# A change to a kernel

A Trainium2 kernel in Tile. Each change is traced through the code before it is run; then its result is given, and at the end why.

## The inputs

From the reference program:

~~~python
D_MODEL = 1024
BATCH = 1
SEQ = 512
DEPTH = 1
CHUNK = 64
N_HEADS = 16
N_KV_HEADS = 4
HEAD_DIM = 64
WINDOW = 128
WINDOW_CHUNKS = WINDOW // CHUNK
N_BUCKETS = 32
MAX_DISTANCE = 128
LRU_WIDTH = D_MODEL
LRU_BLOCKS = 16
LRU_BLOCK = LRU_WIDTH // LRU_BLOCKS
CONV_WIDTH = 4
LRU_C = 8.0
D_FF = 2816
RMS_EPS = 1e-6
Q_W = N_HEADS * HEAD_DIM
KV_W = N_KV_HEADS * HEAD_DIM
IN_W = Q_W + 2 * KV_W + 2 * LRU_WIDTH
N_BRANCHES = 2
NEG_INF = -1e30
kernel_name = "hybrid_rglru_swa_sink_macaron"
_drawn_inputs = setup_inputs
def setup_inputs(seed: int = 0) -> dict:
    key = jax.random.key(seed)
    ks = jax.random.split(key, 32)
    f32 = jnp.float32
    L, D = DEPTH, D_MODEL
    def nrm(k, shape, scale):
        return jax.random.normal(k, shape, f32) * scale
    def gain(k):
        return 1.0 + 0.05 * jax.random.normal(k, (L, D), f32)
    a0 = jax.random.uniform(ks[10], (L, LRU_WIDTH), f32, 0.9, 0.999)
    return {
        "x": jax.random.normal(ks[0], (BATCH, SEQ, D), f32),
        "ffn1_pre_g": gain(ks[1]),
        "ffn1_w1": nrm(ks[2], (L, D, D_FF), D ** -0.5),
        "ffn1_w3": nrm(ks[3], (L, D, D_FF), D ** -0.5),
        "ffn1_w2": nrm(ks[4], (L, D_FF, D), D_FF ** -0.5),
        "ffn1_post_g": gain(ks[5]),
        "mix_pre_g": gain(ks[6]),
        "w_in": nrm(ks[7], (L, D, IN_W), D ** -0.5),
        "conv_w": nrm(ks[8], (L, CONV_WIDTH, LRU_WIDTH), CONV_WIDTH ** -0.5),
        "conv_b": nrm(ks[9], (L, LRU_WIDTH), 0.02),
        "rg_a_w": nrm(ks[11], (L, LRU_BLOCKS, LRU_BLOCK, LRU_BLOCK), LRU_BLOCK ** -0.5),
        "rg_a_b": nrm(ks[12], (L, LRU_WIDTH), 0.1),
        "rg_x_w": nrm(ks[13], (L, LRU_BLOCKS, LRU_BLOCK, LRU_BLOCK), LRU_BLOCK ** -0.5),
        "rg_x_b": nrm(ks[14], (L, LRU_WIDTH), 0.1),
        "lru_lambda": jnp.log(a0) - jnp.log1p(-a0),
        "w_lru_out": nrm(ks[15], (L, LRU_WIDTH, D), LRU_WIDTH ** -0.5),
        "attn_sinks": nrm(ks[16], (L, N_HEADS), 0.5),
        "rel_bias": nrm(ks[17], (N_BUCKETS, N_HEADS), 0.5),
        "w_attn_out": nrm(ks[18], (L, Q_W, D), Q_W ** -0.5),
        "w_gate": nrm(ks[19], (L, D, N_BRANCHES * D), D ** -0.5),
        "b_gate": nrm(ks[20], (L, N_BRANCHES * D), 0.1),
        "w_o": nrm(ks[21], (L, D, D), D ** -0.5),
        "mix_post_g": gain(ks[22]),
        "ffn2_pre_g": gain(ks[23]),
        "ffn2_w1": nrm(ks[24], (L, D, D_FF), D ** -0.5),
        "ffn2_w3": nrm(ks[25], (L, D, D_FF), D ** -0.5),
        "ffn2_w2": nrm(ks[26], (L, D_FF, D), D_FF ** -0.5),
        "ffn2_post_g": gain(ks[27]),
    }
def setup_inputs(seed=0):
    import zlib
    import numpy as np
    out = dict(_drawn_inputs(seed))
    spreads = {}
    factors = {'rg_a_b': 3.773, 'attn_sinks': 8.0, 'ffn2_post_g': 3.935}
    for name, (base, spread) in spreads.items():
        noise = np.random.default_rng([zlib.crc32(name.encode()), seed]).standard_normal(out[name].shape)
        drawn = base * np.exp(spread * noise) if base else spread * noise
        out[name] = __import__('jax').numpy.asarray(drawn.astype(out[name].dtype))
    for name, factor in factors.items():
        out[name] = (out[name] * factor).astype(out[name].dtype)
    return out
~~~

## The kernel

This version passes the check below. Parts that the changes do not touch are left out, as marked.

~~~python
from contextlib import ExitStack
import numpy as np
import concourse.bass as bass
import concourse.tile as tile
from concourse import mybir
from concourse._compat import with_exitstack
from concourse.masks import make_identity
F32 = mybir.dt.float32
F32R = mybir.dt.float32r
AF = mybir.ActivationFunctionType
ALU = mybir.AluOpType
P = 128
SEQ = 512
D = 1024
KT = D // P
D_FF = 2816
FT = D_FF // P
NT = SEQ // P
N_HEADS = 16
# ... lines 20 to 22 left out
EPS = 1e-6
# ... lines 24 to 40 left out
def hybrid_layer(ctx: ExitStack, tc: tile.TileContext, a: dict, out: bass.AP):
    nc = tc.nc
    act, dve, pool, pe, sp = nc.scalar, nc.vector, nc.gpsimd, nc.tensor, nc.sync
    cp = ctx.enter_context(tc.tile_pool(name="cp", bufs=1))
# ... lines 45 to 48 left out
    def slot(shape, dt=F32, name="s"):
        uid[0] += 1
        return sb.tile(shape, dt, tag="slot", name=f"{name}_{uid[0]}")
    def bank(name="ps"):
        uid[0] += 1
        return pp.tile([P, 512], F32, tag="ps", name=f"{name}_{uid[0]}")
    def small(w, name="m", bufs=4):
        uid[0] += 1
        return sm.tile([P, w], F32, tag=f"sm{w}", name=f"{name}_{uid[0]}", bufs={1: 11, 4: 12}.get(w, bufs))
    def f32(ap):
        return ap.bitcast(F32)
# ... lines 60 to 65 left out
    veps = cp.tile([P, NT], F32, name="veps")
    cp.tile([P, 168], F32, name="gap")
    sm.tile([P, 240], F32, name="gap2", bufs=1)
    uT = cp.tile([P, 2, KT, SEQ], F32R, name="uT")
    h = {}
    h_scr = tc.dram_tile([NT, P, D], F32, name="h_scr")
    def h_load(src):
        for t in range(NT):
# ... lines 74 to 81 stand in the diff
            order.extend([(na, i), (nb, i)])
        for i in range(n, FT, 2):
# ... lines 84 to 90 stand in the diff
    order += [("wq", 0), ("wq", 1)]
    paired.update(range(len(order), len(order) + 8))
    order += [("xg", i) for i in range(8)]
    att_units = [("wq", 2), ("lru", 0), ("wq", 3), ("lru", 1), ("wq", 4), ("wq", 5), ("lru", 2), ("lru", 3)]
    att_units += [("wq", 6), ("lru", 4), ("wq", 7), ("lru", 5), ("lru", 6), ("lru", 7)]
    att_units += [("wg", i) for i in range(8, WGP)]
    order += att_units
    paired.update(range(len(order), len(order) + 16 - WGP))
    order += [("wg", i) for i in range(WGP, 16)]
# ... lines 100 to 106 stand in the diff
    def dma_one(k):
        if k not in loaded:
            nm, i = order[k]
            raws[k] = slot([P, D], name=f"raw_{nm}{i}")
            sp.dma_start(out=raws[k], in_=a[nm][i * P : (i + 1) * P, :])
            loaded.add(k)
    def dma_to(n):
        while st["dma"] < min(n, len(order)):
            dma_one(st["dma"])
            st["dma"] += 1
    def split_dma(r, src, shape=(P, D), hi=None):
        lo = slot(list(shape), F32R, name="wlo")
        if hi is None:
            hi = slot(list(shape), F32R, name="whi")
            act.activation(hi, r, AF.Copy)
        act.activation(lo, r, AF.Copy, scale=-1.0)
        pool.dma_start(out=lo, in_=src, accum_op=ALU.add)
        return hi, lo
    def split_to(n):
        while st["split"] < min(n, len(order)) and st["split"] not in paired:
            k = st["split"]
            dma_to(k + 1)
            r = raws.pop(k)
            if order[k] in BY_DMA:
                nm, i = order[k]
                pairs[k] = split_dma(r, a[nm][i * P : (i + 1) * P, :])
            else:
                hi = slot([P, D], F32R, name="whi")
                lo = slot([P, D], F32R, name="wlo")
                if order[k] in BY_POOL:
                    pool.tensor_copy(hi, r)
                else:
                    act.activation(hi, r, AF.Copy)
                dve.tensor_tensor(out=lo, in0=r, in1=f32(hi), op=ALU.subtract)
                pairs[k] = (hi, lo)
            st["split"] += 1
    def get(nm, i, ahead=2, rawahead=3):
        k = st["get"]
        assert order[k] == (nm, i), (order[k], nm, i)
        dma_to(k + 1 + ahead)
        split_to(k + 1 + ahead)
        dma_to(st["split"] + rawahead)
        st["get"] += 1
        return pairs.pop(k)
    due = []
    now = [0]
    def later(n, fn, rank=1):
        uid[0] += 1
        due.append((now[0] + n, rank, uid[0], fn))
    def point(flush=False):
        now[0] += 1
        while True:
            first = min((d[0] for d in due), default=None)
            if first is None or (first > now[0] and not flush):
                return
            item = min(d for d in due if d[0] == first) if flush else min((d for d in due if d[0] <= now[0]), key=lambda d: d[1:])
            due.remove(item)
            item[3]()
    def split2(hi, lo, src):
        act.activation(hi, src, AF.Copy)
        dve.tensor_tensor(out=lo, in0=src, in1=f32(hi), op=ALU.subtract)
    def mm_feat(ps, w, c0=0, c1=SEQ, xh=None, xl=None, ks=range(KT)):
# ... lines 169 to 178 left out
    def unit(nm, i, **kw):
        w = get(nm, i)
        ps = bank("f")
        mm_feat(ps, w, **kw)
        return ps
    def mm_tok(acc, x, t, w, first, last, ns=(0, 1)):
        wh, wl = w
        c = slice(t * P, (t + 1) * P)
        for n in ns:
            s = slice(n * 512, (n + 1) * 512)
            pe.matmul(acc[n], x[:, 0, c], wh[:, s], start=first, stop=False)
            pe.matmul(acc[n], x[:, 0, c], wl[:, s], start=False, stop=False)
            pe.matmul(acc[n], x[:, 1, c], wh[:, s], start=False, stop=last)
    NEWT = -0.5 * D**0.5
    class Rstd2:
        def first(self, ss, eps=D * EPS):
            self.b, self.v, self.r, self.e, self.r2 = (small(1, x) for x in ("b", "v", "r", "e", "r2"))
            dve.tensor_scalar(out=self.b, in0=ss[:, 0:1], scalar1=eps, scalar2=None, op0=ALU.add)
        def root(self, ss):
            act.activation(self.r, ss[:, 1:2], AF.Abs_reciprocal_sqrt, bias=self.b)
            dve.tensor_scalar(out=self.v, in0=ss[:, 1:2], scalar1=self.b, scalar2=None, op0=ALU.add)
        def value(self):
            dve.tensor_scalar(out=self.e, in0=self.r, scalar1=self.v, scalar2=self.r, op0=ALU.mult, op1=ALU.mult)
            dve.tensor_scalar(out=self.r2, in0=self.e, scalar1=-3.0, scalar2=self.r, op0=ALU.add, op1=ALU.mult)
            return self.r2
    def rstd4(s4):
        v, r, e, r2 = (small(NT, x) for x in ("v", "r", "e", "r2"))
        dve.tensor_scalar(out=v, in0=s4, scalar1=D * EPS, scalar2=None, op0=ALU.add)
# ... lines 207 to 209 left out
        dve.scalar_tensor_tensor(out=r2, in0=e, scalar=-3.0, in1=r, op0=ALU.add, op1=ALU.mult)
        dve.tensor_scalar(out=veps, in0=v, scalar1=EPS, scalar2=None, op0=ALU.mult)
        return r2
    def bcast(name):
        t = slot([P, D], name=f"bc_{name}")
# ... lines 215 to 226 stand in the diff
            if n:
                rs.root(ss)
            else:
                rs.first(ss, eps)
        r = rs.value()
        if mid:
            mid()
        if last:
            cs = [slice(0, 512), slice(512, 768), slice(768, D)]
        for n, c in enumerate(cs):
# ... lines 237 to 243 stand in the diff
        rs = Rstd2()
        def half(n, c):
            act.activation(junk[:, c], h[t][:, c], AF.Square, accum_out=ss[:, n : n + 1])
# ... lines 247 to 253 stand in the diff
        rs.root(ss)
        r = rs.value()
        dve.scalar_tensor_tensor(out=hg[:, :512], in0=ht[:, :512], scalar=r, in1=gpre[:, :512], op0=ALU.mult, op1=ALU.mult)
        act.activation(hg[:, 512:], hg[:, 512:], AF.Copy, scale=r)
        return hg
    def transpose_mm(hg):
        banks = []
        for half in range(2):
            ps = bank("tr")
            for k in range(4):
                kk = half * 4 + k
                pe.transpose(ps[:, k * P : (k + 1) * P], hg[:, kk * P : (kk + 1) * P], ident)
            banks.append(ps)
        return banks
    def transpose_out(banks, t, xf=None, parts=(0, 1)):
        c = slice(t * P, (t + 1) * P)
        for half, ps in enumerate(banks):
            ks = slice(half * 4, half * 4 + 4)
            v = ps.rearrange("p (k c) -> p k c", k=4)
            if 0 in parts:
                act.activation(uT[:, 0, ks, c], v, AF.Copy)
            if 1 in parts:
                dve.tensor_tensor(out=uT[:, 1, ks, c], in0=v, in1=f32(uT[:, 0, ks, c]), op=ALU.subtract)
        if xf:
            transpose_xf(banks, t, xf)
    def transpose_xf(banks, t, xf, halves=(0, 1)):
        for half in halves:
# ... lines 281 to 287 stand in the diff
        def accs(t):
# ... lines 289 to 314 stand in the diff
        gpost = bcast(gpost_name)
        gpre = bcast(gpre_name) if gpre_name else None
        if gpre_name:
            pool.tensor_scalar(out=gpre, in0=gpre, scalar1=NEWT, scalar2=None, op0=ALU.mult)
        us, trs = {}, {}
        ep = lambda t: D * EPS if eps is None else eps[:, t : t + 1]
        split_to(st["get"] + len(first))
        dma_to(st["split"] + 2)
        for t in range(NT):
            for ns in ((0,), (1,)):
                for k in range(F, n):
                    mm_tok(accs(t), xs[k], t, w[k], k == 0, k == n - 1, ns)
            if not gpre_name:
# ... lines 328 to 334 stand in the diff
            if t >= 1:
# ... lines 336 to 342 stand in the diff
            return
        t = NT - 1
        ws, bs = [], []
        def start(ks=range(KT)):
            i = len(bs)
            ws.append(get(*first[i], ahead=len(first) - 1 - i, rawahead=2))
            bs.append(bank("f"))
            if i < len(first) - 1:
                mm_feat(bs[i], ws[i], 0, 256, ks=ks)
        def between():
            transpose_out(trs[t - 1], t - 1, parts=(0,))
            transpose_xf(trs[t - 2], t - 2, xf, (0,))
# ... lines 355 to 361 stand in the diff
        start(range(1))
        trs[t] = transpose_mm(us[t])
        transpose_out(trs[t], t)
        transpose_xf(trs[t - 1], t - 1, xf)
        transpose_xf(trs[t], t, xf)
        if then:
            then()
        k0, k1 = range(KT // 2), range(KT // 2, KT)
        mm_feat(bs[2], ws[2], 0, 256, ks=k0[1:])
        start()
        get_ahead()
        mm_feat(bs[0], ws[0], 256, 512)
        mm_feat(bs[1], ws[1], 256, 512)
        mm_feat(bs[2], ws[2], 256, 512, ks=k0)
        mm_feat(bs[2], ws[2], ks=k1)
        mm_feat(bs[3], ws[3])
        return bs
# ... lines 379 to 402 stand in the diff
        for k in range(4):
            s = slice(k * P, (k + 1) * P)
            xh, xl = x(0, k), x(1, k)
            first = k == 0 and not more
            pe.matmul(ps, wh[:, s], xh, start=first, stop=False, skip_group_check=True)
            pe.matmul(ps, wl[:, s], xh, start=False, stop=False, skip_group_check=True)
            pe.matmul(ps, wh[:, s], xl, start=False, stop=k == 3, skip_group_check=True)
        if mark:
# ... lines 411 to 424 stand in the diff
            self.ready.add((m, i))
            k = self.k0 + 2 * m
            if i == 0:
                if k not in loaded or k + 1 not in loaded:
                    self.raws(m)
                s12, s34 = slot([P, 2 * QH], name="S12"), slot([P, 2 * QH], name="S34")
                self.w[m] = {"r": (raws.pop(k), raws.pop(k + 1)), "s": (s12, s34)}
            W = self.w[m]
            (ra, rb), (s12, s34) = W["r"], W["s"]
            a11, a12, a21, a22 = ra[:, :QH], ra[:, QH:], rb[:, :QH], rb[:, QH:]
            def both(src, w=2 * QH):
                hi = slot([P, w], F32R, name="whi")
                lo = slot([P, w], F32R, name="wlo")
                split2(hi, lo, src)
                return hi, lo
            def halves(p, a, b):
                W[a] = p[0][:, :QH], p[1][:, :QH]
                W[b] = p[0][:, QH:], p[1][:, QH:]
            def sums34(e):
                e.tensor_tensor(out=s34[:, QH:], in0=a12, in1=s12[:, QH:], op=ALU.subtract)
                e.tensor_tensor(out=s34[:, :QH], in0=a11, in1=a21, op=ALU.subtract)
            if i == 0:
                e = eng or pool
                e.tensor_tensor(out=s12[:, :QH], in0=a21, in1=a22, op=ALU.add)
                e.tensor_tensor(out=s12[:, QH:], in0=s12[:, :QH], in1=a11, op=ALU.subtract)
                if self.R is None:
                    sums34(e)
            elif i == 1:
                halves(both(ra), "a11", "a12")
            elif i == 2:
                if self.R is not None:
                    sums34(dve)
                halves(both(s12), "s1", "s2")
            elif i == 3:
                halves(both(s34), "s3", "s4")
            elif i == 4:
                t = slot([P, 2, QH], F32R, name="w22")
                split2(t[:, 0, :], t[:, 1, :], a22)
                W["a22"] = t[:, 0, :], t[:, 1, :]
            if all((m, x) in self.ready for x in range(5)):
                del W["r"], W["s"]
        def run(self, tail, hooks={}):
# ... lines 467 to 469 left out
            last = silu = lambda: None
            for n, (nm, f) in enumerate(self.jobs):
                W = self.w.pop(n)
                first = nm == self.na
                tmp = slot([P, 4, 256], name="ct")
                q1, q5, u, v = (tmp[:, i, :] for i in range(4))
# ... lines 476 to 478 left out
                bu, bx, bc = (bank("c")[:, :256] for _ in range(3))
# ... lines 480 to 494 left out
                if n == len(self.jobs) - 1:
# ... lines 496 to 498 left out
                self.prep(n + 1, 2)
                def c11():
                    mm_s(W["a12"], X["b21"], bc)
                    del W["a11"], W["a12"]
                    dve.tensor_tensor(out=c[:, 0, :256], in0=bc, in1=q1, op=ALU.add)
                if n < len(self.jobs) - 1:
                    c11()
                mm_s(W["s4"], X["b22"], bx, True)
                dve.tensor_tensor(out=c[:, 0, 256:], in0=bx, in1=u, op=ALU.add)
                self.prep(n + 1, 3)
                silu()
                silu = lambda: None
                mm_s(W["s3"], X["t3"], bu, True)
                del W["s3"], W["s4"]
                act.activation(v, bu, AF.Copy)
                dve.tensor_tensor(out=c[:, 1, 256:], in0=v, in1=q5, op=ALU.add)
                if n == len(self.jobs) - 1:
                    tail()
# ... lines 517 to 524 stand in the diff
                def last(W=W, bu=bu, c=c, f=f, first=first):
                    mm_s(W.pop("a22"), X["t4"], bu, True)
                    if first and self.R is not None:
                        act.activation(c[:, 1, :256], bu, AF.Copy)
                        dve.tensor_tensor(out=c, in0=c, in1=self.R, op=ALU.mult)
                        return lambda: act.activation(c, c, AF.Silu)
                    if first:
                        act.activation(c[:, 1, :256], bu, AF.Silu)
                        act.activation(c[:, 0, :], c[:, 0, :], AF.Silu)
# ... lines 534 to 541 stand in the diff
            X, end = self.X, len(self.jobs) - 1
            assert st["get"] == st["split"] == self.k0, (st, self.k0)
            st["get"] = st["split"] = self.k0 + 2 * len(self.jobs)
            self.raws(2)
            last = mult = parts = lambda: None
            gelu = lambda v: act.activation(v, v, AF.Gelu_apprx_tanh)
            for n, (nm, f) in enumerate(self.jobs):
                W = self.w.pop(n)
                tmp = slot([P, 4, 256], name="ct")
                q1, q5, u, v = (tmp[:, i, :] for i in range(4))
                c = slot([P, 2, SEQ], name="cc")
                bu, bx, bc = (bank("c")[:, :256] for _ in range(3))
                mm_s(W["a11"], X["b11"], bu)
                act.activation(q1, bu, AF.Copy)
                mm_s(W["s1"], X["t1"], bx)
                act.activation(q5, bx, AF.Copy)
                self.prep(n + 1, 1)
                between(n)
                last()
                mm_s(W["s2"], X["t2"], bu, True)
                act.activation(u, bu, AF.Copy)
                mult()
                self.prep(n + 1, 2)
# ... lines 565 to 585 left out
                def last(W=W, bu=bu, c=c):
# ... lines 587 to 599 left out
    class GatePairs(Pairs):
        def run(self, gz, bias, tail):
# ... lines 602 to 604 left out
            last = lambda: None
            for n, (nm, f) in enumerate(self.jobs):
                W = self.w[n]
                tmp = slot([P, 4, 256], name="ct")
                q1, q5, u, v = (tmp[:, i, :] for i in range(4))
                c = gz[f // 2] = slot([P, 2, SEQ], name="g")
                bu, bx, bc = (bank("c")[:, :256] for _ in range(3))
# ... lines 612 to 645 left out
                def last(W=W, bu=bu, c=c, gate=gate):
# ... lines 647 to 658 left out
    def load_w(u, kp):
        nm, i = order[u]
        c = slice(kp * 2 * P, (kp + 1) * 2 * P)
        sp.dma_start(out=raw3[u][:, c], in_=a[nm][i * P : (i + 1) * P, c])
    warm = slot([P, 256], F32R, name="warm")
    pool.memset(f32(warm), 0.0)
    psw = bank("w")
    for _ in range(WARM):
# ... lines 667 to 673 left out
    sp.dma_start(out=vec, in_=a["vec"])
    for kp in range(KT // 2):
        if kp:
            load_w(0, kp)
        if kp:
            load_x(2 * kp)
        load_w(1, kp)
        load_w(2, kp)
        if kp:
# ... lines 683 to 689 stand in the diff
    dma_to(NS + 3)
    dma_one(pairs_a.k0)
    dma_one(pairs_a.k0 + 1)
    make_identity(nc, ident)
    ones = slot([P, P], F32R, name="ones")
    pool.memset(f32(ones), 1.0)
    ps = [bank("f") for _ in range(NS)]
    def split_first(u, kp):
        c = slice(kp * 2 * P, (kp + 1) * 2 * P)
        hi, lo = pair3[u]
        split2(hi[:, c], lo[:, c], raw3[u][:, c])
    for k in range(KT):
# ... lines 702 to 705 left out
        act.activation(uT[:, 0, k, :], xk, AF.Copy, scale=g)
        dve.scalar_tensor_tensor(out=uT[:, 1, k, :], in0=xk, scalar=g, in1=f32(uT[:, 0, k, :]), op0=ALU.mult, op1=ALU.subtract)
# ... lines 708 to 710 left out
        s_ = slice(k * P, (k + 1) * P)
        for (hi, lo), p_ in zip(pair3, ps):
# ... lines 713 to 718 left out
    def scaled(k):
        for th in range(2):
            act.activation(xg[k // 4, th][:, k % 4, :], xts[k // 2][:, k % 2, th * 256 : th * 256 + 256], AF.Copy,
                           scale=vec[:, V_G1 + k : V_G1 + k + 1])
# ... lines 723 to 756 left out
    def bias_parts():
        t, u = oh
        n = NREL + 1
        hi, lo = u[:, n : n + N_HEADS], u[:, n + N_HEADS :]
# ... lines 761 to 763 left out
    def bias_rows():
        pse = bank("e")
        hi, lo, u = oh
# ... lines 767 to 799 left out
    def uview(hh, th):
        return lambda e, k: uT[:, e, 4 * hh + k, th * 256 : th * 256 + 256]
    def pair_view(p):
        return lambda e, k: p[e][:, k, :]
    def to_slots(src):
        p = slot([P, 4, 256], F32R, name="Xh"), slot([P, 4, 256], F32R, name="Xl")
        split2(p[0], p[1], src)
        return pair_view(p)
    def to_uT(src, hh, th):
        v = [uT[:, e, 4 * hh : 4 * hh + 4, th * 256 : th * 256 + 256] for e in range(2)]
        split2(v[0], v[1], src)
        return uview(hh, th)
    def single(nm, i, ahead):
        w = get(nm, i, ahead=ahead)
        ps.append(bank("f"))
        mm_feat(ps[-1], w)
    gates = {}
    def gate(f):
        gates[f] = slot([P, 2, SEQ], name="sw")
# ... lines 819 to 825 stand in the diff
        if f not in kept:
            kept[f] = slot([P, 2, SEQ], name="kept")
        act.activation(kept[f][:, i, :], ps[u], AF.Copy)
    def gate_kept(f):
        t = kept[f]
        dve.tensor_tensor(out=t[:, 0, :], in0=t[:, 0, :], in1=Rb[:, 0, :], op=ALU.mult)
# ... lines 832 to 839 stand in the diff
        (1, lambda: t_sum(0)), (1, lambda: t_split(0)), (2, lambda: t_sum(1)),
        (3, lambda: P_(0, 0, dve)), (3, lambda: t_split(1)), (3, squares), (4, root),
        (5, lambda: P_(0, 1)), (5, lambda: t_sum(2)), (6, factor), (6, lambda: gate(0)), (7, lambda: swiglu(0)), (6, lambda: dma_to(pairs_a.k0 + 4)),
        (7, lambda: t_sum(3)), (7, lambda: t_split(2)), (8, lambda: P_(0, 2)), (7, lambda: gate(1)), (8, lambda: swiglu(1)),
        (9, lambda: P_(0, 3)), (9, lambda: P_(0, 4)), (10, lambda: t_split(3)), (10, lambda: P_(1, 0, dve)),
        *((2 * u - 3, lambda u=u: keep(u)) for u in range(2 * NG, 2 * NC1 - 1)),
    ):
        later(n, fn)
    for k in range(4):
        scaled(k)
    split_to(NS + 2)
    for k in range(4, KT):
        scaled(k)
    xts.clear()
    for u, ahead in zip(order[NS : 2 * NC1], [1] * (2 * NC1 - NS - 1) + [0]):
        single(*u, ahead)
    point(True)
    xg.clear()
    tg.clear()
# ... lines 859 to 877 stand in the diff
            v = a[nm].rearrange("(i two) p q -> two p i q", two=2)
            for par, c in enumerate(cs):
                pool.dma_start(out=r[64 * par : 64 * par + 64, :, c : c + 64], in_=v[par])
        hi = slot([P, KT, P], F32R, name="rghi")
        lo = slot([P, KT, P], F32R, name="rglo")
        act.activation(hi, r, AF.Copy)
        dve.tensor_tensor(out=lo, in0=r, in1=f32(hi), op=ALU.subtract)
        return hi, lo
# ... lines 886 to 890 left out
    def conv(ps, i):
        s0 = slot([P, 2, SEQ], name="xc_t")
        lru[i] = s0
        xc = s0[:, 0, :]
        act.activation(xc, ps, AF.Identity, scale=vcol(V_CW, 24 + i), bias=vcol(V_CB, i))
        for sh in (1, 2, 3):
            dve.scalar_tensor_tensor(
                out=xc[:, sh:], in0=ps[:, : SEQ - sh], scalar=vcol(V_CW, 8 * (3 - sh) + i),
                in1=xc[:, sh:], op0=ALU.mult, op1=ALU.add)
    def rg_gates(i):
# ... lines 901 to 903 left out
        xs = slot([P, 2, SEQ], F32R, name="xcs")
# ... lines 905 to 919 left out
        two = (rg_wait.pop(i - 1), me)
# ... lines 921 to 932 left out
        act.activation(e, t, AF.Exp, scale=cneg[:, i : i + 1], bias=cneg[:, i : i + 1])
        act.activation(t, t, AF.Tanh, scale=chalf[:, i : i + 1], bias=chalf[:, i : i + 1])
# ... lines 935 to 941 left out
        act.activation(t, t, AF.Sqrt, scale=0.25)
# ... lines 943 to 966 left out
    for n, (key, o_) in enumerate((("t1", (0, 0)), ("t3", (0, 1)), ("t2", (1, 1)), ("t4", (1, 0)))):
        later(T_AT[0][n], lambda key=key, o_=o_: t_hi(key, xf[o_]), 3)
        later(T_AT[1][n], lambda key=key, o_=o_: t_lo(key, xf.pop(o_)), 3)
    for i, p in enumerate(PREP_AT):
        later(p, lambda i=i: pairs_g.prep(0, i), 3)
    later(PREP_1, lambda: pairs_g.prep(1, 0), 3)
    for n, p in enumerate(RAW_AT):
        later(p, lambda n=n: [dma_one(pairs_g.k0 + 2 * n + j) for j in range(2)], 3)
    lru, scans = {}, []
    for i, p in enumerate(CONV_AT):
        later(p, lambda i=i: conv(xr_ps[i], i))
    for i, p in enumerate(RG_AT):
        later(p, lambda i=i: rg_gates(i))
    for i in range(8):
        later(DECAY_AT[i], lambda i=i: rg_decay(i), 3)
        later(SCAN_AT[i], lambda i=i: rg_scan(i), 4)
# ... lines 983 to 991 left out
        ps = unit("wg", i)
        later(1, lambda i=i, ps=ps: gate_out(i, ps))
# ... lines 994 to 1006 left out
        ps = unit("wk", i)
        later(1, lambda i=i, ps=ps: k_out(i, ps))
# ... lines 1009 to 1014 left out
        ps = bank("v")
# ... lines 1016 to 1023 left out
        later(1, lambda t=t, o=o: v_out(t, o))
# ... lines 1025 to 1035 left out
        ps = unit("wq", i)
        later(1, lambda i=i, ps=ps: q_out(i, ps))
# ... lines 1038 to 1053 left out
    def att_s(g, j):
        n = 256 if j else 128
        k0 = (j - 1) * P if j else 0
# ... lines 1057 to 1070 left out
        def scores():
            for x in range(4):
                dve.tensor_tensor_reduce(
                    out=pt[:, x, b0:256], in0=pss[x // 2][:, (x % 2) * 256 : (x % 2) * 256 + n], in1=BT[g][:, x, b0:256],
                    scale=1.0, scalar=sk[:, x : x + 1], op0=ALU.add, op1=ALU.max, accum_out=m[:, x : x + 1])
# ... lines 1076 to 1097 left out
        for ps, kt in zip(pss, kts):
            for x in range(4):
                pe.transpose(ps[:, x * P : (x + 1) * P], pt[:, x, kt * P : (kt + 1) * P], ident)
        def out():
            for ps, kt in zip(pss, kts):
                split2(PH[:, kt, :], PL[:, kt, :], ps)
        later(ATT_LAG[3], out)
        later(ATT_LAG[4], lambda: att_o(g, j, PH, PL, kts))
    def att_o(g, j, PH, PL, kts):
# ... lines 1107 to 1109 left out
        ps = bank("o")
# ... lines 1111 to 1116 left out
        def out():
            both = slot([P, 768], name="o")
            lo = both[0:64, :512]
            if j % 2:
                dve.tensor_copy(lo, ps[64:128, :])
            else:
                act.activation(lo, ps[64:128, :], AF.Copy)
            o = both[:, 512:].rearrange("p (a q) -> p a q", a=2)
            hi_, lo_ = (x.rearrange("p (pr par q) -> p pr par q", pr=2, par=2) for x in (ps[0:64, :], lo))
            for par, r0 in ((0, 0), (1, 64)):
                dve.tensor_tensor(out=o[r0 : r0 + 64, :, :], in0=hi_[:, :, par, :], in1=lo_[:, :, par, :], op=ALU.add)
            later(1, lambda: split(o))
        def split(o):
# ... lines 1130 to 1144 left out
        later(p, lambda i=i: pairs_m.prep(0, i), 4)
    for n, p in enumerate(GRAW_AT):
        later(p, lambda n=n: dma_one(pairs_m.k0 + n), 3)
    for n, p in enumerate(TB_AT):
        later(p, lambda n=n: t_back(f"t{n + 1}"), 3)
    for n in range(len(steps)):
        later(1 + int(n * ATT_STEP) + (n >= 4), lambda n=n: emit_step(n))
    for nm, i in att_units:
        w = w_first or get(nm, i)
        w_first = None
        ps = bank("f")
# ... lines 1156 to 1179 left out
    hid, tn = Hidden(), []
    X2 = {"b11": uview(0, 0), "b21": uview(1, 0), "b22": uview(1, 1)}
    pairs_b = Pairs(("w1b", "w3b"), NC2, FT, X2, hid)
    dma_one(pairs_b.k0)
    dma_one(pairs_b.k0 + 1)
    for i, at_ in enumerate((2, 5, 7, 9, 11)):
        later(at_, lambda i=i: pairs_b.prep(0, i))
    for i in range(8):
        if i:
            w = get("wao", i)
        ps = bank("f")
        mm_feat(ps, w, xh=xh, xl=xl)
        later(1, lambda i=i, ps=ps: mg_out(i, ps))
    del xh, xl, OH, OL, KS, QS, BT
    h_load([h_scr[t] for t in range(NT)])
    xf = {(hh, th): slot([P, 4, 256], name="xf") for hh in range(2) for th in range(2)}
    def operands():
        act.activation(small(4, "tiny")[:, 0:1], vec[:, 0:1], AF.Silu)
        t = [slot([P, 4, 256], name="T") for _ in range(4)]
        tn.extend(t)
        dve.tensor_tensor(out=t[0], in0=xf[0, 1], in1=xf[0, 0], op=ALU.subtract)
        X2["t1"] = to_slots(t[0])
        dve.tensor_tensor(out=t[1], in0=xf[1, 1], in1=t[0], op=ALU.subtract)
        X2["t2"] = to_slots(t[1])
        pool.tensor_tensor(out=t[2], in0=xf[1, 1], in1=xf[0, 1], op=ALU.subtract)
# ... lines 1205 to 1222 stand in the diff
ATT_STEP = 2.2
ATT_LAG = (1, 1, 4, 1, 3, 1)
RG_LAG = 2
DECAY_AT = (9, 10, 13, 14, 17, 18, 21, 22)
# ... lines 1227 to 1232 left out
NSLOT = 42
WGP = 14
GP_AT = ((0, 36), (1, 38), (2, 39), (3, 40), (4, 42))
GRAW_AT = (29, 30)
# ... lines 1237 to 1244 stand in the diff
def _cols(w):
    k, f = w.shape
    return np.ascontiguousarray(w.reshape(k // P, P, f // P, P).transpose(2, 1, 0, 3)).reshape(-1, k)
def _chan(v):
    return v.reshape(-1, P).T
def kernel(**inputs):
# ... lines 1251 to 1253 left out
    x = i["x"].reshape(SEQ, D)
    w_in = i["w_in"][0]
    wv = w_in[:, 1280:1536].reshape(2, 4, P, 256).transpose(0, 2, 1, 3).reshape(2 * P, D)
# ... lines 1257 to 1264 left out
    host = {
        "x": x, "xT": x.T, "vec": vec, "onehot": _onehot(), "rel_bias": i["rel_bias"],
        "w1a": _cols(i["ffn1_w1"][0]), "w3a": _cols(i["ffn1_w3"][0]), "w2a": i["ffn1_w2"][0],
# ... lines 1268 to 1288 left out
~~~

## The check

Each version is built for the chip and then run in the instruction-level simulator with its race detector on. The run must end, and the outputs must be finite and agree with the reference within bounds. A version can fail by a data race, a semaphore race, a deadlock, NaN or inf, wrong values, a read of memory that it has not written, or a refusal by the build. The simulator fills memory that was never written with NaN and refuses most reads of bytes that still belong to an earlier tile. Tile gives a tile its slot at its first write; tiles of one tag take their slots in the order in which the code first writes them, while other ready work may be reordered; a deadlock over slots is found when the kernel is built. The race detector takes semaphore waits and drains, with what follows from them, as order. Queue order serves between TensorE's matmuls and transposes, except in the row-tile case below; on another engine it does not order a compute instruction's write after an earlier compute instruction's read, whatever the distance. It also counts as data races, when nothing orders them, two engines on one PSUM bank and 32-partition quadrant, reads included; two matmuls from different row tiles of one tiling mode into one bank and quadrant; and two Pool instructions in which different Q7 cores both read or both write the same 16 partitions, the cores being counted from each operand's start partition. A wait on an engine's compute instruction covers its earlier compute instructions. Most reads of SBUF or PSUM bytes last written under another tensor's name are refused, padding included.

## Change 1, to the kernel above

~~~diff
--- before.py
+++ after.py
@@ -74,8 +74,8 @@
             h[t] = slot([P, D], name="h")
             sp.dma_start(out=h[t], in_=src[t])
     order = []
-    def want(name, n):
-        order.extend((name, i) for i in range(n))
+    def want(name, n, first=0):
+        order.extend((name, i) for i in range(first, n))
     paired = set()
     def want_ffn(na, nb, n):
         for i in range(n):
@@ -84,7 +84,7 @@
             paired.update(range(len(order), len(order) + 4))
             order.extend([(na, i), (na, i + 1), (nb, i), (nb, i + 1)])
     want_ffn("w1a", "w3a", NC1)
-    want("w2a", FT)
+    want("w2a", FT, SF)
     order += [("xr", i) for i in range(8)]
     order += [("wg", i) for i in range(8)]
     order += [("wk", 0), ("wk", 1), ("wv", 0), ("wv", 1)]
@@ -100,7 +100,7 @@
     order += [("wao", i) for i in range(8)]
     want("wo", 8)
     want_ffn("w1b", "w3b", NC2)
-    want("w2b", FT)
+    want("w2b", FT, SF)
     st = {"dma": 0, "split": 0, "get": 0}
     raws, pairs = {}, {}
     loaded = set()
@@ -215,12 +215,16 @@
         src = a[name]
         pool.dma_start(out=t, in_=bass.AP(tensor=src.tensor, offset=src.offset, ap=[[0, P], [1, D]]))
         return t
-    def post_norm(acc, t, gpost, scale, dst, after=None, last=False, eps=D * EPS, mid=None):
+    def post_norm(acc, t, gpost, scale, dst, after=None, last=False, eps=D * EPS, mid=None, part=None):
         ss = small(2, "ss")
         fg = slot([P, D], name="fg")
         junk = slot([P, D], name="junk")
         cs = [slice(n * 512, (n + 1) * 512) for n in range(2)]
         rs = Rstd2()
+        if part:
+            for n, o in enumerate(part):
+                dve.tensor_tensor(out=o, in0=acc[n], in1=o, op=ALU.add)
+            acc = part
         for n, c in enumerate(cs):
             act.activation(junk[:, c], acc[n], AF.Square, accum_out=ss[:, n : n + 1])
             dve.scalar_tensor_tensor(out=fg[:, c], in0=acc[n], scalar=scale, in1=gpost[:, c], op0=ALU.mult, op1=ALU.mult)
@@ -237,7 +241,7 @@
             dve.scalar_tensor_tensor(out=dst[:, c], in0=fg[:, c], scalar=r, in1=h[t][:, c], op0=ALU.mult, op1=ALU.add)
             if after:
                 after(n, c)
-    def norms(acc, t, gpost, scale, gpre, spill, eps, mid=None):
+    def norms(acc, t, gpost, scale, gpre, spill, eps, mid=None, part=None):
         hg = slot([P, D], name="hg")
         junk = slot([P, D], name="junk")
         ss = small(2, "ss")
@@ -247,7 +251,7 @@
             if n:
                 rs.first(ss)
                 dve.tensor_tensor(out=hg[:, c], in0=h[t][:, c], in1=gpre[:, c], op=ALU.mult)
-        post_norm(acc, t, gpost, scale * NEWT, h[t], half, eps=eps, mid=mid)
+        post_norm(acc, t, gpost, scale * NEWT, h[t], half, eps=eps, mid=mid, part=part)
         ht = h[t]
         if spill:
             sp.dma_start(out=h_scr[t], in_=h.pop(t))
@@ -281,7 +285,7 @@
             ps = banks[half]
             v = ps.rearrange("p (k c) -> p k c", k=4)
             act.activation(xf[half, t // 2][:, :, (t % 2) * P : (t % 2 + 1) * P], v, AF.Copy)
-    def tok_gemm(nm, xs, n, R, gpost_name, scale, gpre_name, first, x_to=None, xf=None, spill=False, then=None, eps=None):
+    def tok_gemm(nm, xs, n, R, gpost_name, scale, gpre_name, first, x_to=None, xf=None, spill=False, then=None, eps=None, pre=None):
         F = n - R
         acc = {}
         w = {}
@@ -289,26 +293,29 @@
             if t not in acc:
                 acc[t] = [bank("acc"), bank("acc")]
             return acc[t]
-        pre = min(2, F)
         x_to = x_to or (lambda k: None)
-        for k in range(pre):
-            x_to(k + 1)
-            w[k] = get(nm, k, ahead=pre - k + 1)
         if pre:
+            pre.run()
+        else:
+            both = min(2, F)
+            for k in range(both):
+                x_to(k + 1)
+                w[k] = get(nm, k, ahead=both - k + 1)
             for tt in ((0, 1), (2, 3)):
-                for k in range(pre):
+                for k in range(both):
                     for t in tt:
                         mm_tok(accs(t), xs[k], t, w[k], k == 0, False)
                         if t % 2:
                             point()
-        for k in range(pre, F):
-            x_to(k + 2)
-            w[k] = get(nm, k, ahead=2 + (R - 2) * (k + 1) // F)
-            for t in range(NT):
-                mm_tok(accs(t), xs[k], t, w[k], k == 0, False)
-                if t % 2:
-                    point()
+            for k in range(both, F):
+                x_to(k + 2)
+                w[k] = get(nm, k, ahead=2 + (R - 2) * (k + 1) // F)
+                for t in range(NT):
+                    mm_tok(accs(t), xs[k], t, w[k], k == 0, False)
+                    if t % 2:
+                        point()
         point(True)
+        part = pre.part if pre else lambda t: None
         for k in range(F, n):
             x_to(k + 1)
             w[k] = get(nm, k, ahead=max(0, n - 1 - k), rawahead=2)
@@ -328,7 +335,7 @@
                 o = slot([P, D], name="o")
                 def store(nn, c, t=t, o=o):
                     sp.dma_start(out=out[t * P : (t + 1) * P, c], in_=o[:, c])
-                post_norm(acc[t], t, gpost, scale * NEWT, o, store, t == NT - 1)
+                post_norm(acc[t], t, gpost, scale * NEWT, o, store, t == NT - 1, part=part(t))
                 continue
             if t == NT - 1:
                 break
@@ -336,7 +343,7 @@
                 trs[t - 1] = transpose_mm(us[t - 1])
             if t == NT - 2:
                 transpose_out(trs[t - 1], t - 1)
-            us[t] = norms(acc[t], t, gpost, scale, gpre, spill, ep(t))
+            us[t] = norms(acc[t], t, gpost, scale, gpre, spill, ep(t), part=part(t))
             if t == 1:
                 transpose_out(trs[t - 1], t - 1, xf)
         if not gpre_name:
@@ -355,7 +362,7 @@
         start(range(3))
         trs[t - 1] = transpose_mm(us[t - 1])
         mm_feat(bs[0], ws[0], 0, 256, ks=range(3, KT))
-        us[t] = norms(acc[t], t, gpost, scale, gpre, spill, ep(t), between)
+        us[t] = norms(acc[t], t, gpost, scale, gpre, spill, ep(t), between, part(t))
         transpose_out(trs[t - 1], t - 1, parts=(1,))
         transpose_xf(trs[t - 2], t - 2, xf, (1,))
         start()
@@ -379,24 +386,133 @@
     def get_ahead():
         split_to(st["get"] + 2)
         dma_to(st["split"] + 3)
-    def silu_mul(ps1, ps3, t=None):
+    def silu_mul(ps1, ps3, t=None, out=None):
         t = t or slot([P, 2, SEQ], name="sw")
+        out = t[:, 1, :] if out is None else out
         act.activation(t[:, 0, :], ps1, AF.Silu)
-        dve.tensor_tensor(out=t[:, 1, :], in0=ps3, in1=t[:, 0, :], op=ALU.mult)
-        return t[:, 1, :]
+        dve.tensor_tensor(out=out, in0=ps3, in1=t[:, 0, :], op=ALU.mult)
+        return out
     class Hidden:
         def __init__(self):
-            self.f, self.t, self.done = [], {}, 0
+            self.f, self.t, self.done, self.eo = {}, {}, SF, {}
+        def place(self, f, own=None):
+            if f >= SF:
+                return own
+            g = f // 4
+            if g not in self.eo:
+                self.eo[g] = [slot([P, 2, SEQ], name="hEO") for _ in range(2)]
+            return self.eo[g][f % 2][:, f // 2 % 2, :]
         def to(self, n):
-            while self.done < min(n, len(self.f)):
-                assert self.f[self.done] is not None
+            while self.done < n and self.done in self.f:
                 hT = slot([P, 2, SEQ], F32R, name="hT")
-                split2(hT[:, 0, :], hT[:, 1, :], self.f[self.done])
-                self.f[self.done] = None
+                split2(hT[:, 0, :], hT[:, 1, :], self.f.pop(self.done))
                 self.t[self.done] = hT
                 self.done += 1
         def __getitem__(self, k):
             return self.t[k]
+    class Halves:
+        GS = (1, 2, 3, 0)
+        LOADS = (("b11", 0), ("b11", 1), ("b12", 0), ("b11", 2), ("b12", 1), ("b11", 3), ("b12", 2), ("b12", 3),
+                 *((b, i) for b in ("b22", "b21") for i in range(4)))
+        PRODUCTS = (("b11", 0, 0), ("b12", 0, 1), ("b12", 0, 1), ("b21", 1, 0), ("b11", 0, 0), ("b22", 1, 0), ("b21", 1, 1))
+        NAMES = ("m1", "m5", "m6", "m2", "m7", "m3", "m4")
+        def __init__(self, nm, hid, hooks):
+            self.nm, self.hid, self.hooks = nm, hid, hooks
+            self.raw, self.ops, self.loaded, self.ready = {}, {}, 0, 0
+            self.bank, self.c = {}, {}
+        def load(self, n):
+            while self.loaded < min(n, len(self.LOADS)):
+                b, i = self.LOADS[self.loaded]
+                g = self.GS[i]
+                r = self.raw[b, i] = slot([P, 2, 512], name=f"raw_{self.nm}")
+                src = a[self.nm]
+                row = (4 * g + int(b[1]) - 1) * P
+                sp.dma_start(out=r, in_=bass.AP(
+                    tensor=src.tensor, offset=src.offset + row * D + 512 * (int(b[2]) - 1), ap=[[D, P], [2 * P * D, 2], [1, 512]]))
+                self.loaded += 1
+        def x(self, i, odd, half):
+            return self.hid.eo[self.GS[i]][odd][:, :, half * 256 : half * 256 + 256]
+        def sums(self, m, i):
+            T = lambda o, p, q, op, e=pool: e.tensor_tensor(out=self.raw[o, i], in0=self.raw[p, i], in1=self.raw[q, i], op=op)
+            S = lambda o, p, q, op, e: e.tensor_tensor(out=self.x(i, *o), in0=self.x(i, *p), in1=self.x(i, *q), op=op)
+            if m == "first":
+                T("b12", "b12", "b11", ALU.subtract)
+                S((0, 1), (0, 1), (1, 1), ALU.add, dve)
+            elif m == "m5":
+                T("b12", "b22", "b12", ALU.subtract)
+                S((0, 1), (0, 1), (0, 0), ALU.subtract, dve)
+            elif m == "m6":
+                T("b11", "b12", "b11", ALU.subtract)
+                S((0, 0), (1, 1), (0, 1), ALU.subtract, dve)
+            elif m == "m2":
+                S((1, 0), (1, 0), (0, 1), ALU.subtract, pool)
+                T("b21", "b21", "b12", ALU.subtract)
+        def prep(self, n):
+            while self.ready < min(n, 28):
+                u = self.ready
+                self.ready += 1
+                m, i = u // 4, u % 4
+                self.load(min(u + 9, 16))
+                b, odd, half = self.PRODUCTS[m]
+                hi, lo = (slot([P, 2, 512], F32R, name=x) for x in ("whi", "wlo"))
+                if u < 3:
+                    xs = slot([P, 2, 2, 256], F32R, name="hx")
+                else:
+                    xs = uT[:, :, (u + 1) % 8, :].rearrange("p e (j c) -> p e j c", j=2)
+                src = self.raw[b, i]
+                act.activation(hi, src, AF.Copy)
+                if (m, i) in LO_DMA:
+                    act.activation(lo, src, AF.Copy, scale=-1.0)
+                    pool.dma_start(out=lo, in_=src, accum_op=ALU.add)
+                xsrc = self.x(i, odd, half)
+                act.activation(xs[:, 0, :, :], xsrc, AF.Copy)
+                if (m, i) not in LO_DMA:
+                    dve.tensor_tensor(out=lo, in0=src, in1=f32(hi), op=ALU.subtract)
+                dve.tensor_tensor(out=xs[:, 1, :, :], in0=xsrc, in1=f32(xs[:, 0, :, :]), op=ALU.subtract)
+                self.ops[u] = hi, lo, xs
+                self.sums(self.NAMES[m], i)
+                if m == 0:
+                    self.sums("first", i)
+        def unit(self, u):
+            m = u // 4
+            key = "bu" if self.NAMES[m] in ("m1", "m6", "m7", "m4") else "bx" if self.NAMES[m] in ("m5", "m3") else "bc"
+            start = key not in self.bank
+            if start:
+                self.bank[key] = [bank("hw") for _ in range(2)]
+            hi, lo, xs = self.ops.pop(u)
+            for j in range(2):
+                for t, ps in enumerate(self.bank[key]):
+                    c = slice(t * P, (t + 1) * P)
+                    first = start and j == 0
+                    pe.matmul(ps, xs[:, 0, j, c], hi[:, j, :], start=first, stop=False, skip_group_check=True)
+                    pe.matmul(ps, xs[:, 0, j, c], lo[:, j, :], start=False, stop=False, skip_group_check=True)
+                    pe.matmul(ps, xs[:, 1, j, c], hi[:, j, :], start=False, stop=u % 4 == 3, skip_group_check=True)
+        def out(self, m):
+            copy, add = {"m1": ("q1", "bu"), "m5": ("q5", "bx"), "m6": ("u", "bu"), "m4": ("v", "bu")}, {
+                "m2": ("q1", "bc"), "m7": ("q5", "bu"), "m3": ("u", "bx")}
+            if m in copy:
+                k, b = copy[m]
+                self.c[k] = slot([P, 2, 512], name="hc")
+                for t, ps in enumerate(self.bank[b]):
+                    act.activation(self.c[k][:, t, :], ps, AF.Copy)
+            else:
+                k, b = add[m]
+                for t, ps in enumerate(self.bank[b]):
+                    o = self.c[k][:, t, :]
+                    dve.tensor_tensor(out=o, in0=ps, in1=o, op=ALU.add)
+        def part(self, t):
+            return [self.c[k][:, t % 2, :] for k in (("q1", "u"), ("v", "q5"))[t // 2]]
+        def run(self):
+            for u in range(28):
+                self.prep(u + 4)
+                for fn in self.hooks.get(u, ()):
+                    fn()
+                self.unit(u)
+                if u % 4 == 3:
+                    later(2, lambda m=self.NAMES[u // 4]: self.out(m), 0)
+                point()
+            self.raw.clear()
+            self.hid.eo.clear()
     QH = 4 * P
     def mm_s(wa, x, ps, more=False, mark=True):
         wh, wl = wa
@@ -411,14 +527,16 @@
             point()
     class Pairs:
         def __init__(self, names, f0, f1, X, hid=None, R=None):
-            self.R = R
+            self.R, self.more = R, None
             self.jobs = [(nm, f) for f in range(f0, f1, 2) for nm in names]
             self.na, self.X, self.hid = names[0], X, hid
             self.k0 = order.index((self.na, f0))
             self.w, self.c1, self.ready = {}, {}, set()
         def raws(self, m):
-            k = self.k0 + 2 * len(self.jobs)
-            dma_to(min(self.k0 + 2 * m + 2, k) + max(0, m + 1 - len(self.jobs)))
+            k, more = self.k0 + 2 * len(self.jobs), max(0, m + 1 - len(self.jobs))
+            dma_to(min(self.k0 + 2 * m + 2, k) + (0 if self.more else more))
+            if self.more and more:
+                self.more(2 * more)
         def prep(self, m, i, eng=None):
             if m >= len(self.jobs) or (m, i) in self.ready:
                 return
@@ -517,8 +635,10 @@
                     c11()
                 if not first:
                     c1 = self.c1[f]
-                    dve.tensor_tensor(out=c1[:, 0, :], in0=c1[:, 0, :], in1=c[:, 0, :], op=ALU.mult)
-                    dve.tensor_tensor(out=c1[:, 1, 256:], in0=c1[:, 1, 256:], in1=c[:, 1, 256:], op=ALU.mult)
+                    to = self.hid.f
+                    to.update((f + i, self.hid.place(f + i, c1[:, i, :])) for i in range(2))
+                    dve.tensor_tensor(out=to[f], in0=c1[:, 0, :], in1=c[:, 0, :], op=ALU.mult)
+                    dve.tensor_tensor(out=to[f + 1][:, 256:], in0=c1[:, 1, 256:], in1=c[:, 1, 256:], op=ALU.mult)
                 self.prep(n + 1, 4)
                 self.prep(n + 2, 0)
                 self.raws(n + 3)
@@ -534,8 +654,7 @@
                         act.activation(c[:, 1, 256:], c[:, 1, 256:], AF.Silu)
                     else:
                         c1 = self.c1.pop(f)
-                        dve.tensor_tensor(out=c1[:, 1, :256], in0=bu, in1=c1[:, 1, :256], op=ALU.mult)
-                        self.hid.f += [c1[:, 0, :], c1[:, 1, :]]
+                        dve.tensor_tensor(out=self.hid.f[f + 1][:, :256], in0=bu, in1=c1[:, 1, :256], op=ALU.mult)
             last()
     class GeluPairs(Pairs):
         def run(self, scans, yh, yl, tail, between):
@@ -683,7 +802,6 @@
             load_x(2 * kp + 1)
     dma_to(NS + 2)
     hid, X1 = Hidden(), {}
-    hid.f = [None] * NC1
     Rb = slot([P, 2, SEQ], name="Rb")
     pairs_a = Pairs(("w1a", "w3a"), NC1, FT, X1, hid, Rb)
     h_load([a["x"][t * P : (t + 1) * P, :] for t in range(NT)])
@@ -819,7 +937,7 @@
         dve.tensor_tensor(out=gates[f][:, 0, :], in0=ps[2 * f], in1=Rb[:, 0, :], op=ALU.mult)
     def swiglu(f):
         t = gates.pop(f)
-        hid.f[f] = silu_mul(t[:, 0, :], ps[2 * f + 1], t)
+        hid.f[f] = silu_mul(t[:, 0, :], ps[2 * f + 1], t, hid.place(f))
     kept = {}
     def keep(u):
         f, i = u // 2, u % 2
@@ -832,8 +950,8 @@
         act.activation(t[:, 0, :], t[:, 0, :], AF.Silu)
     def swiglu_kept(f):
         t = kept.pop(f)
-        dve.tensor_tensor(out=t[:, 1, :], in0=t[:, 0, :], in1=t[:, 1, :], op=ALU.mult)
-        hid.f[f] = t[:, 1, :]
+        hid.f[f] = hid.place(f)
+        dve.tensor_tensor(out=hid.f[f], in0=t[:, 0, :], in1=t[:, 1, :], op=ALU.mult)
     X1.update((b, uview(*q)) for b, q in (("b11", (0, 0)), ("b21", (1, 0)), ("b22", (1, 1))))
     P_ = pairs_a.prep
     for n, fn in (
@@ -859,19 +977,25 @@
     late = {(0, 1): [lambda: keep(2 * NC1 - 1)], (1, 1): [bias_in], (2, 3): [bias_parts], (3, 1): [bias_rows]}
     for i in range(P // 16):
         late[4 + i, 1] = [lambda i=i: bias_spread(i)]
-    def w2_ahead():
-        hid.to(hid.done + 1)
-        split_to(st["split"] + 1)
-    pairs_a.run(w2_ahead, late)
+    for f in range(NG, NC1):
+        late[12 + 2 * (f - NG), 3] = [lambda f=f: gate_kept(f)]
+        late[13 + 2 * (f - NG), 3] = [lambda f=f: swiglu_kept(f)]
+    def tail_hooks(hid):
+        def some(n):
+            hid.to(n)
+            split_to(st["get"] + n - SF)
+        return {u: [lambda n=n: (dma_to(st["get"] + n - SF + 1), some(n))] for u, n in zip((16, 18, 20, 22, 24, 26), range(SF + 1, FT + 1))}
+    h.clear()
+    half = Halves("w2a", hid, tail_hooks(hid))
+    half.hooks.setdefault(12, []).append(lambda: h_load([a["x"][t * P : (t + 1) * P, :] for t in range(NT)]))
+    pairs_a.more = half.load
+    pairs_a.run(lambda: half.prep(half.ready + 1), late)
     X1 = pairs_a = late = None
-    for f in range(NG, NC1):
-        later(1, lambda f=f: gate_kept(f))
-        later(3, lambda f=f: swiglu_kept(f))
     later(10, softplus)
     xf = {(hh, th): slot([P, 4, 256], name="xf") for hh in range(2) for th in range(2)}
     bs = tok_gemm(
-        "w2a", hid, FT, RF, "ffn1_post_g", 0.5, "mix_pre_g", [("xr", i) for i in range(4)], hid.to, xf=xf, spill=True, eps=veps)
-    hid = None
+        "w2a", hid, FT, RF, "ffn1_post_g", 0.5, "mix_pre_g", [("xr", i) for i in range(4)], hid.to, xf=xf, spill=True, eps=veps, pre=half)
+    hid = half = None
     def rg_load():
         r = slot([P, KT, P], name="rgraw")
         for nm, cs in (("rg_a_w", (0, 64)), ("rg_x_w", (64, 0))):
@@ -1205,18 +1329,21 @@
         pairs_b.prep(1, 0)
     bs = tok_gemm(
         "wo", mg, KT, RO, "mix_post_g", 1.0, "ffn2_pre_g",
-        [("w1b", 0), ("w3b", 0), ("w1b", 1), ("w3b", 1)], xf=xf, then=operands)
+        [("w1b", 0), ("w3b", 0), ("w1b", 1), ("w3b", 1)], xf=xf, spill=True, then=operands)
     dve.tensor_tensor(out=tn[3], in0=xf[1, 0], in1=tn[1], op=ALU.subtract)
     xf.clear()
-    hid.f.append(silu_mul(bs[0], bs[1]))
+    hid.f[0] = silu_mul(bs[0], bs[1], out=hid.place(0))
     X2["t3"] = to_slots(tn[2])
-    hid.f.append(silu_mul(bs[2], bs[3]))
+    hid.f[1] = silu_mul(bs[2], bs[3], out=hid.place(1))
     del bs
     late = {(0, 1): [lambda: X2.update(t4=to_uT(tn[3], 0, 1)), tn.clear]}
     pairs_b.prep(1, 1)
-    pairs_b.run(w2_ahead, late)
+    half = Halves("w2b", hid, tail_hooks(hid))
+    half.hooks.setdefault(12, []).append(lambda: h_load([h_scr[t] for t in range(NT)]))
+    pairs_b.more = half.load
+    pairs_b.run(lambda: half.prep(half.ready + 1), late)
     X2 = pairs_b = None
-    tok_gemm("w2b", hid, FT, RF, "ffn2_post_g", 0.5, None, [], hid.to)
+    tok_gemm("w2b", hid, FT, RF, "ffn2_post_g", 0.5, None, [], hid.to, pre=half)
 CONV_AT = (0, 1, 2, 4, 5, 6, 8, 10)
 RG_AT = (3, 5, 7, 9, 11, 13, 15, 17)
 WARM = 18
@@ -1237,8 +1364,10 @@
 TB_AT = (34, 35, 36, 37)
 BY_DMA = {("wg", i) for i in range(2)}
 BY_POOL = {("wg", i) for i in range(2, 8)} | {("wk", 0), ("wk", 1)}
-RF = 7
+SF = 16
+RF = FT - SF
 RO = 6
+LO_DMA = {(m, i) for m in range(1, 7) for i in (1, 3)}
 NC1 = 4
 NG = 2
 NC2 = 2
~~~

### Trace

1. Diff in order.
- `want(name, n, first=0)`: w2a and w2b enter `order` only from SF = 16, so units 16..21.
- - `post_norm`/`norms`: new `part`, to which VectorE adds `acc[n]` in place, [P,512] each.
- `tok_gemm`: new `pre`. The first-F loops run only without `pre`; otherwise `pre.run()` runs.
- `silu_mul`: optional output. `Hidden`: dict `f`, `done` starts at 16, `eo` holds pair tiles for f < 16.
- `Halves`: seven products, six "ps" banks, "slot" tiles, uT as scratch, a DMA accumulate into `lo`.
- `Pairs`: `more`, and outputs go to `hid.place`.
- Call sites: `h.clear()`, reload of x or h_scr, `spill=True` for wo.
- Constants: SF = 16, RF = 6, LO_DMA.

2. Is `order` consistent with `get`? `tok_gemm` with n = 22 and R = RF = 6 gives F = 16, and its loop `for k in range(F, n)` calls `get(nm, k)` for k = 16..21. `want("w2a", FT, SF)` supplies exactly 16..21, so the assert in `get` holds.

3. Does the algebra match? Write A by (token half, odd) and B by (parity, column half).
- m1 = A11·B11.
- "first" sets b12 = B12−B11 and x(0,1) = A21+A22, and m5 uses both.
- After m5, b12 = B22−B12+B11 = T2 and x(0,1) = S2. m6 uses both.
- After m6, b11 = T2−B11 = B22−B12 and x(0,0) = A22−S2 = A11−A21. These are the m7 operands.
- m2 = A12·B21. After it, x(1,0) = A12−S2 and b21 = B21−T2.
- m3 = (A12−S2)·B22, and m4 = A22·(B21−T2).
- Bank bu sums m1, m6, m7, m4. Bank bx sums m5, m3.
- q1 = m1+m2; u = m1+m6+m5+m3; q5 = m5+m1+m6+m7; v = m1+m6+m7+m4.
`part` maps t = 0,1 to (q1, u) and t = 2,3 to (v, q5), which are C11, C12, C21, C22.

4. Are row placements right? `row = (4 * g + parity) * P` with a step of 2·P·D over two blocks gives f = 4g+parity and 4g+2+parity. `place(f)` gives group f//4, tile f%2, index f//2%2, the same f. For f = 14 that is g 3, even, index 1, matching row block 4·3+0+2.

5. Is the raw load ready at its use? Unit 0 calls `load(9)`. "first" for i = 0 reads b11,0 and b12,0, which are loads 0 and 2. For i = 3 (u = 3) it needs b12,3, load 7; `load(12)` covers it. m5 for i = 0 (u = 4) reads b22,0, load 8, under `load(13)`. m2 for i = 3 (u = 15) reads b21,3, load 15, under `load(16)`.

6. Can the uT scratch be overwritten early? From u = 3 the index is (u+1)%8: u = 3 → 4, u = 4 → 5, u = 11 → 4. `prep` runs four units ahead of `unit`, so at u = 11 the matmuls of unit 3 have been issued in the code. These are accesses to one tile, whose write-after-read Tile tracks. The last `Pairs` reads of uT precede in code except where the tail preps ahead. The two tail calls prep one unit each (u = 0 and u = 1), which use slots rather than uT.

7. Is the `lo` DMA legal? `pool.dma_start(... accum_op=ALU.add)` has GpSimd issue, and an accumulate is software-DGE only, as the Trainium skill's DMA page states. `lo` = −hi is written by ScalarE first, and Tile orders the DMA after it. The raw sum that overwrites `src` comes later in code and waits on the DMA's read.

8. PSUM inside `Halves`: `first = start and j == 0` gives each of the two banks per key one start=True over all 512 columns; m6, m7, m4 and m3 continue in the same tiles. `later(2, ...)` emits the m1 output at the second point. That is after unit 4, before m6 touches bu at unit 8. Likewise m7's output is emitted before m4 starts at unit 24. Six banks suffice by this count.

9. Who opens the group in the final `acc` banks? `point(True)` follows `pre.run()`, then weights are fetched, and the unchanged loop is:
`for k in range(F, n): mm_tok(accs(t), xs[k], t, w[k], k == 0, k == n - 1, ns)`.
Before the change, k = 0 had been issued in the `both` loop. That loop now sits in the `else` branch, and `pre` is a `Halves`. For t = 0, ns = (0,) the first trip is k = 16, so `k == 0` is False and `mm_tok` issues `pe.matmul(acc[n], x[:, 0, c], wh[:, s], start=False, stop=False)`. A middle trip, k = 18, is also False; the last, k = 21, sets only stop. No trip for any of the eight `acc` tiles has start=True.

10. Does another line clear the bits or data? `accs(t)` only does `acc[t] = [bank("acc"), bank("acc")]`; no memset follows, and no hunk of `tok_gemm` touches the flag. The "ps" banks are reused: "hw" tiles wrote all 512 columns of six of them, and "c" tiles wrote 256 columns. The Trainium skill's PSUM page says a matmul without first_mm adds where the bit is set, and bits stay set until the next first_mm over that bank and quadrant. So the first matmul into a fresh `acc` tile reads old sums belonging to an "hw" tile and adds to them. Those bytes were never written under the `acc` name.

11. How would this show? The ownership rule refuses most reads of bytes last written under another tensor's name, and accumulation where the written bit is set is such a read. If the simulator did not apply that rule to the accumulate, old products would be added to the output and values would be wrong. A group check at the build is also conceivable, since `mm_tok` does not pass `skip_group_check`, but no printed line settles it.

12. Remaining places. `part` operands: one PSUM and one SBUF input on VectorE, legal. `hid.f` keeps views of f < 16 past `eo.clear()`; whether that delays slot release is not printed, nor can the 42-slot total be formed. `h_load` from h_scr reads what `spill=True` stored for all four t in `norms`; Tile orders the DRAM tile. For layer x, `h.clear()` precedes the reload at hook 12.

13. Weighing: the missing start in step 9 is certain on every schedule and occurs in the first w2a accumulation. Slot deadlock stays open but unsupported. The forecast is a refused read of an earlier tile's PSUM bytes, with wrong values as the near alternative.

Verdict before the run: it reads memory that it has not written, or goes out of bounds (chance of passing: 5 in 100).

### Result

The version read memory that it had not written, or went out of bounds.

~~~text
RuntimeError: Attempt to read data for psum tensor acc_549_3530 (id: 72) accessed memory that's potentially conflicting with
  - c_406_2686 (line 54, id: 65)
~~~

## Trying a fix

Steps 9 and 10 found this fault: acc_549_3530 (id 72) is the never-started accumulator, and the earlier bytes are those of c_406_2686 (id 65), a `Pairs` bank rather than an "hw" tile. A repair must start each group at F when `pre` is set.

~~~diff
--- before.py
+++ after.py
@@ -331,5 +331,5 @@
             for ns in ((0,), (1,)):
                 for k in range(F, n):
-                    mm_tok(accs(t), xs[k], t, w[k], k == 0, k == n - 1, ns)
+                    mm_tok(accs(t), xs[k], t, w[k], k == (F if pre else 0), k == n - 1, ns)
             if not gpre_name:
                 o = slot([P, D], name="o")
~~~

With `pre`, trip 16 now starts each of the eight banks before anything adds to it, in both FFNs; the "wo" call keeps its start in the `both` loop. The patch adds no tile or instruction. The build had already got past slot allocation, so a slot deadlock is unlikely. A race or a value error in the later, not yet simulated code, such as the `part` additions or the second reload of `h_scr`, remains the lesser risk. Chance of passing: 88 in 100.

The patched version passed the check.

The run confirms that starting each `acc` group at F clears the refused read, and that no second fault stood behind it in the check; the patched version was not run on a chip. The patch cures the fault, since stale sums are no longer added. It adds no order and gives up no part of the change. The `Halves` banks already get their start from `start and j == 0`, so no other printed place needs mending.

## Why change 1 failed

Most reads of bytes last written under another tensor's name are refused, and a matmul without a start counts as such a read where the written bit is set. The rule comes from the check. Before the change the `k == 0` trip always ran, in the first loop of `tok_gemm`, and its `start=True` opened every group.

A chip's result would be wrong too. The PSUM page of the Trainium skill says a matmul without `first_mm` adds where the written bit is set. A "c" group wrote 256 columns, so stale sums would be added there, and over all 512 columns of a reused "hw" bank (not run).

The trace in hindsight. Right, by the right cause. Step 9 decided it, and step 13 picked the refused read over wrong values.

False, step 10: "reads old sums belonging to an "hw" tile"; the message names a "c" tile for the bank it caught.

False, step 6: "`prep` runs four units ahead of `unit`"; `prep(u + 4)` readies units up to u + 3, three ahead, which still leaves unit 3 issued before unit 11 is prepared.

The patched version shows that the doubts left open in step 12 (slots, views of `eo`) cause no failure in the check, and its values agree with the reference, as the algebra of step 3 requires. The slot total rested on left-out lines.

To carry over. When a change moves the first iterations of a matmul accumulation into a branch that can be skipped, recompute which trip now comes first for each PSUM bank and check that its start flag is true there, unless the bank's tile is zeroed first and no matmul into it has the flag.
